# A change to a kernel

A Trainium2 kernel in raw Bass. Each change is traced through the code before it is run; then its result is given, and at the end why.

## The inputs

From the reference program:

~~~python
D_MODEL = 1024
BATCH = 1
SEQ = 256
DEPTH = 2
HEAD_DIM = 64
MOBA_HEADS = 8
MOBA_BLOCK = 256
MOBA_TOPK = 3
SB_HEADS = 8
MLA_HEADS = 8
MLA_Q_LORA = 256
MLA_KV_LORA = 128
MLA_NOPE = 64
MLA_ROPE = 32
MLA_V = 64
MLA_QK = MLA_NOPE + MLA_ROPE
ROPE_THETA = 500000.0
PARTIAL_ROT = HEAD_DIM // 4
Q_BLOCK = 128
D_FF = 2816
N_BRANCH = 3
BRANCH_W = 512
N_SUB = 3
EPS = 1e-6
MOBA_W = MOBA_HEADS * HEAD_DIM
SB_W = SB_HEADS * HEAD_DIM
SPLIT_1 = 3 * MOBA_W
SPLIT_2 = SPLIT_1 + 3 * SB_W
SPLIT_3 = SPLIT_2 + MLA_Q_LORA
SPLIT_4 = SPLIT_3 + MLA_KV_LORA
SPLIT_5 = SPLIT_4 + MLA_ROPE
N_IN = SPLIT_5 + N_BRANCH * D_MODEL
ROPE_THETA_2 = 10000.0
NORM_EPS = 1e-6
BIG = 1e9
NSA_HEADS = 8
NSA_KV_GROUPS = 2
NSA_HEADS_PER_GROUP = NSA_HEADS // NSA_KV_GROUPS
CMP_BLOCK = 32
CMP_STRIDE = 16
CMP_HIDDEN = 256
SLC_BLOCK = 64
SLC_TOPK = 16
WINDOW = 512
NSA_WIDTH = NSA_HEADS * HEAD_DIM
NSA_KV_WIDTH = NSA_KV_GROUPS * HEAD_DIM
DIFF_HEADS = 4
DIFF_QK_WIDTH = DIFF_HEADS * 2 * HEAD_DIM
def setup_inputs(seed=0):
    out = dict(first_inputs(seed))
    for name, value in second_inputs(seed + 1).items():
        if name != "x":
            out[name + "_2"] = value
    return out
def setup_inputs(seed=0):
    import zlib
    import numpy as np
    out = dict(_drawn_inputs(seed))
    spreads = {}
    factors = {'mla_q_norm': 4.281,
     'cmp_pos_k_2': 25.289,
     'cmp_k_w2_2': 2.675,
     'cmp_pos_v_2': 5.178,
     'diff_lq1_2': 4.712,
     'diff_lk1_2': 8.0,
     'diff_lq2_2': 3.483,
     'diff_lk2_2': 8.0,
     'diff_subln_2': 4.208,
     'sgu_norm_2': 8.0,
     'b_merge_2': 8.0,
     'sgu_b_2': 3.443,
     'ffn_norm_2': 2.92}
    for name, (base, spread) in spreads.items():
        noise = np.random.default_rng([zlib.crc32(name.encode()), seed]).standard_normal(out[name].shape)
        drawn = base * np.exp(spread * noise) if base else spread * noise
        out[name] = __import__('jax').numpy.asarray(drawn.astype(out[name].dtype))
    for name, factor in factors.items():
        out[name] = (out[name] * factor).astype(out[name].dtype)
    return out
~~~

## The kernel

This version passes the check below. Parts that the changes do not touch are left out, as marked.

~~~python
import math
from collections import Counter
from contextlib import ExitStack, contextmanager
import numpy as np
import concourse.bass as bass
from concourse import mybir
F32 = mybir.dt.float32
F32R = mybir.dt.float32r
I32 = mybir.dt.int32
ALU = mybir.AluOpType
ACT = mybir.ActivationFunctionType
AX = mybir.AxisListType
P = 128
S = 256
# ... lines 15 to 122 left out
    def nth(self, name, n):
        assert n >= 1, (name, n)
        return self.sems[name], self.value(name, n)
    @contextmanager
    def loop(self, count, per):
        before = Counter(self.n)
        with self.eng.Fori(0, count) as turn:
            self.loops.append((turn, per))
            yield turn
            self.loops.pop()
        for name in set(self.n) | set(per):
            made = self.n[name] - before[name]
            assert made in (0, per.get(name, 0)), (name, made)
            if made or not self.loops:
                self.n[name] = before[name] + per.get(name, 0) * count
def build(nc, w, ada, xin, cin, posin, const_in, block1_in, par1_in, block2_in, norms2_in, final_in, out):
    ctx = ExitStack()
    with ctx:
        def sb(name, shape, dt=F32):
            return ctx.enter_context(nc.sbuf_tensor(name, [P] + list(shape), dt))
        raw = sb("raw", [RING, TW])
        whi = sb("whi", [RING, TW], F32R)
        wlo = sb("wlo", [RING, TW], F32R)
        x = sb("x", [2, D])
        hx = sb("hx", [2, KD, S], F32R)
        hhi, hlo = hx[:, 0, :, :], hx[:, 1, :, :]
        yhi = sb("yhi", [2, 4, S], F32R)
        ylo = sb("ylo", [2, 4, S], F32R)
        smallhi = sb("smallhi", [768], F32R)
        smalllo = sb("smalllo", [768], F32R)
        ff = sb("ff", [4, S])
        adat = sb("adat", [2, D])
        cact = sb("cact", [D])
        merged = sb("merged", [KD, S])
        set_a = sb("set_a", [20, S])
        set_b = sb("set_b", [12, S])
        bufA = sb("bufA", [2, 384])
        bufB = sb("bufB", [2, 384])
        bufC = sb("bufC", [2, 384])
        rstd = sb("rstd", [2, S])
        tables = sb("tables", [4, S])
        tables2 = sb("tables2", [2, S])
        const = sb("const", [N_CONST])
        blk = sb("blk", [max(N_BLOCK1, N_BLOCK2)])
        par1_all = sb("par1_all", [DEPTH * N_PAR1])
        par1 = sb("par1", [N_PAR1])
        norms2_all = sb("norms2_all", [DEPTH * 16])
        norms2 = sb("norms2", [16])
        r_sums = sb("r_sums", [2, 2])
        x_sums = sb("x_sums", [2, 2])
        part = sb("part", [4])
        r_res = sb("r_res", [2])
        r_x = sb("r_x", [2])
        modc = sb("modc", [3, 24])
        modf = sb("modf", [3, 24])
        adac = sb("adac", [3])
        nmax = sb("nmax", [2, 2])
        esum = sb("esum", [2, 2])
        rsum = sb("rsum", [2, 2])
        gts = sb("gts", [2, 24])
        hidT = sb("hidT", [2, 30])
        kcT = sb("kcT", [30])
        vcm = sb("vcm", [2, HD])
        cml = sb("cml", [3, 16])
        lam = sb("lam", [8])
        gate_b = sb("gate_b", [24])
        spare = sb("spare", [1])
        ps = ctx.enter_context(nc.psum_tensor("ps", [P, 8, 512], F32))
        def c(name, rows=P):
            a, b = CONSTS[name]
            return const[0:rows, a:b]
        def c1(name):
            a, b = BLOCK1[name]
            return blk[:, a:b]
        def c2(name):
            a, b = BLOCK2[name]
            return blk[:, a:b]
        def p1(name, i=0, n=None):
            a, b = PAR1[name]
            return par1[:, a + i:a + i + n] if n else par1[:, a:b]
        sq = set_a[:, 0:8, :]
        res = set_a[:, 0:8, :].rearrange("p (t c) s -> p t (c s)", t=2)
        unit_x = set_a[:, 8:16, :].rearrange("p (t c) s -> p t (c s)", t=2)
        g_row = set_b[:, 4:8, :].rearrange("p c s -> p (c s)")
        h32 = merged
        H_BANK = (6, 7, 0, 1)
        ACROSS = ((0, 0), (1, 0), (0, 1), (1, 1))
        ALONG = ((0, 0), (0, 1), (1, 0), (1, 1))
        final_row = adat[:, 0, :]
        ident = c("ident")
        stat = ps[:, 6, :].rearrange("p (c s) -> p c s", c=2)
        names = ["raw_full0", "raw_full1", "raw_full2", "hi_ready", "lo_ready", "tile_used",
                 "ada_full0", "ada_full1", "ada_used", "c_ready", "block1_over", "gt_ready", "first_used",
                 "x_ready", "sq_ready", "bank_done", "bsq_ready", "ga_rms", "gb_rms", "xsq_ready", "x_rms", "u_ready", "u1_ready", "tr_ready",
                 "gcol_ready", "grow_out", "mods_ready", "stat_ready", "t2_ready", "hh_ready", "h_ready",
                 "sil_ready", "gu_free", "a_ready", "gb_ready", "ga_ready", "ub_ready", "ua_ready",
                 "pj_out", "rot_ready", "rope_done",
                 "s_ready", "sm_ready", "e_ready", "p_ready", "t_ready", "pt_ready", "o_ready",
                 "yhi_ready", "y_ready",
                 "z_ready", "zm_ready", "l_ready", "sp_ready", "r_ready", "arg_ready", "w_ready",
                 "kr_ready", "m_free", "mh_ready", "ml_ready",
                 "aux_ready", "aux_out", "xb_ready", "cl_ready", "cs_ready", "cx_ready", "cp_ready",
                 "ct_ready", "ct_out", "rstd_ready", "vsum_ready", "ug_ready", "vr_ready", "oh_ready", "ol_ready",
                 "vs_ready", "sg_ready", "gh_pre", "gh_ready", "gl_ready", "lam_pre", "lam_exp",
                 "ang_ready", "tab_ready", "mix_done", "part_ready",
                 "xb32_ready", "hx_ready", "vq_ready", "odt_ready", "wt_ready"]
        sems = {n: ctx.enter_context(nc.semaphore(n)) for n in names}
        s_load = ctx.enter_context(nc.semaphore("s_load"))
        s_x = ctx.enter_context(nc.semaphore("s_x"))
        s_first = [ctx.enter_context(nc.semaphore(f"s_first{i}")) for i in range(4)]
        s_c = ctx.enter_context(nc.semaphore("s_c"))
        s_const = ctx.enter_context(nc.semaphore("s_const"))
        s_pos = ctx.enter_context(nc.semaphore("s_pos"))
        s_blk1 = ctx.enter_context(nc.semaphore("s_blk1"))
        s_blk2 = ctx.enter_context(nc.semaphore("s_blk2"))
        s_fnorm = ctx.enter_context(nc.semaphore("s_fnorm"))
        s_final = ctx.enter_context(nc.semaphore("s_final"))
        s_out = ctx.enter_context(nc.semaphore("s_out"))
        block = ctx.enter_context(nc.Block())
        def q_moba(h, lo, hi):
            return set_a[64 * (h % 2):64 * (h % 2) + 64, h // 2, lo:hi]
        def k_moba(h, lo, hi):
            return set_a[64 * (h % 2):64 * (h % 2) + 64, 4 + h // 2, lo:hi]
        va = set_a[:, 8:12, :].rearrange("p (t c) s -> p t (c s)", t=2)
        vb = set_b[:, 8:12, :].rearrange("p (t c) s -> p t (c s)", t=2)
        vm = set_a[:, 16:20, :].rearrange("p (t c) s -> p t (c s)", t=2)
        def q_sb(h, lo, hi):
            return set_b[64 * (h % 2):64 * (h % 2) + 64, h // 2, lo:hi]
        def k_sb(h, lo, hi):
            return set_b[64 * (h % 2):64 * (h % 2) + 64, 4 + h // 2, lo:hi]
        def q_mla(h, lo, hi):
            return set_a[0:MLA_QK, h, lo:hi]
        def k_mla(h, lo, hi):
            return set_a[0:MLA_QK, 8 + h, lo:hi]
        pos_in = bufC[:, 0, 0:S].bitcast(I32)
        cq_raw = set_a[:, 12:15, :]
        kr = merged[64:96, 7, :]
        gs = ff[:, :, :]
        a32 = ff[:, 2:4, :]
        gate_sum = set_b[:, 0:2, :]
        up_sum = set_b[:, 2:4, :]
        x2 = set_a[:, 16:20, :].rearrange("p (i g) s -> p i g s", i=2)
        v_slc = set_a[:, 12:14, :]
        v_win = set_a[:, 14:16, :]
        def q_nsa(u, lo, hi):
            h = u // 2
            return set_a[64 * (h % 2):64 * (h % 2) + 64, 4 + h // 2, lo:hi]
        def k_nsa(u, lo, hi):
            h = u // 2
            return set_a[64 * (h % 2):64 * (h % 2) + 64, 8 + 2 * (u % 2) + h // 4, lo:hi]
        pcT = merged[0:N_CMP, :, :].rearrange("p a (b t) -> p (a b) t", b=2)
        od = set_a[:, 8:12, :]
        odt = set_a[:, 12:16, :]
        sq_od = set_a[:, 16:20, :]
        u_act = set_a[:, 0:4, :]
        vg = set_a[:, 4:8, :].rearrange("p (t c) s -> p t (c s)", t=2)
        hid = bufC[0:32, 0, 0:256]
        gT = bufC[0:32, 1, 0:256]
        xb32 = bufA[:, :, :].rearrange("p a b -> p (a b)")[:, 0:480]
        cmpl = bufB[:, 0, 0:240]
        first_ada = [raw[:, i // 2, (i % 2) * D:(i % 2 + 1) * D] for i in range(6)]
        first_ada += [t.rearrange("p a s -> p (a s)") for t in
                      (set_b[:, 0:4, :], set_b[:, 4:8, :], set_b[:, 8:12, :], set_a[:, 8:12, :], set_a[:, 12:16, :],
                       set_a[:, 16:20, :], merged[:, 0:4, :], merged[:, 4:8, :], ff[:, :, :])]
        first_ada += [adat[:, 1, :]]
        class Instance:
            def __init__(self, q, k, units, scale, turns, values, pair_units, rows, double_turn, fused=False):
                self.q, self.k, self.units, self.scale = q, k, units, scale
                self.turns, self.values, self.pair_units = turns, values, pair_units
                self.rows, self.double_turn, self.fused = rows, double_turn, fused
        def head_values(v, h, kb):
            return v[:, kb, HD * h:HD * h + HD]
        moba = Instance(q_moba, k_moba, 8, HD ** -0.5, 8, lambda u, kb: head_values(va, u, kb), 2,
                        lambda u: (64 * (u % 2), 64 * (u % 2) + 64), True)
        mla = Instance(q_mla, k_mla, 8, MLA_QK ** -0.5, 8, lambda u, kb: head_values(vm, u, kb), 2,
                       lambda u: (64 * (u % 2), 64 * (u % 2) + 64), False)
# ... lines 299 to 304 left out
        def _(sp):
# ... lines 306 to 316 left out
                    sp.wait_ge(sems["lo_ready"], turn * RING + j + 1)
                    sp.dma_start(raw[:, j, :], w[bass.ds(turn * RING + (RING + j), 1), :, :]
                                 .rearrange("a p n -> p (a n)")).then_inc(sems[f"raw_full{j}"], 16)
            for i in range(4):
                t, at = i // 2, slice(i % 2 * 512, i % 2 * 512 + 512)
                sp.wait_ge(s_final, i + 1)
                sp.dma_start(out[:, t, at], res[:, t, at]).then_inc(s_out, 16)
            sp.wait_ge(s_out, 64)
        @block.tensor
        def _(pe):
            T = Tally(pe, sems)
            mm = nc.tensor.matmul
            free6 = [None]
            fresh_h = [False]
            def blocks(out_ap, pairs, start=True, stop=True, skip=False):
                last = None
                for i, (sh, sl, mh, ml) in enumerate(pairs):
                    first, end = i == 0, i == len(pairs) - 1
                    mm(out_ap, sh, mh, start=start and first, stop=False, skip_group_check=skip)
                    mm(out_ap, sh, ml, start=False, stop=False, skip_group_check=skip)
                    last = mm(out_ap, sl, mh, start=False, stop=stop and end, skip_group_check=skip)
                return last
            def tile():
                slot = T.n["lo_ready"] % RING
                pe.wait_ge(*T.next("lo_ready"))
                return slot
            def wait_bank6():
                if free6[0]:
                    pe.wait_ge(*T.nth(*free6[0]))
            def open_fill():
                k = T.n["fills"]
                T.n["fills"] += 1
                if k >= 2:
                    pe.wait_ge(*T.nth("pj_out", k - 1))
                return 4 + k % 2
            def features(bank, slot, width=256, nk=KD, chunks=2):
                if fresh_h[0]:
                    for k in range(KD):
                        pe.wait_ge(*T.next("h_ready"))
                        for i in range(chunks):
                            col = k * width + i * P
                            last = blocks(ps[:, bank, i * S:(i + 1) * S],
                                          [(whi[:, slot, col:col + P], wlo[:, slot, col:col + P],
                                            hhi[:, k, :], hlo[:, k, :])],
                                          start=(k == 0 and i == 0), stop=(k == KD - 1), skip=True)
                    fresh_h[0] = False
                    return last
                for i in range(chunks):
                    last = blocks(ps[:, bank, i * S:(i + 1) * S],
                                  [(whi[:, slot, k * width + i * P:k * width + (i + 1) * P],
                                    wlo[:, slot, k * width + i * P:k * width + (i + 1) * P],
                                    hhi[:, k, :], hlo[:, k, :]) for k in range(nk)])
                return last
            def tokens(bank, slot):
                for t in range(2):
                    last = blocks(ps[:, bank, t * S:(t + 1) * S],
                                  [(hhi[:, k, t * P:(t + 1) * P], hlo[:, k, t * P:(t + 1) * P],
                                    whi[:, slot, k * S:(k + 1) * S], wlo[:, slot, k * S:(k + 1) * S])
                                   for k in range(KD)])
                return last
            def project(kind):
                slot = tile()
# ... lines 379 to 384 stand in the diff
                        pe.wait_ge(*T.next("u1_ready" if (t, c_) == (1, 0) else "u_ready"))
                        for m in range(4 * c_, 4 * c_ + 4):
                            at = (m % 2) * S + t * P
                            last = nc.tensor.transpose(ps[:, H_BANK[m // 2], at:at + P],
                                                       unit_x[:, t, m * P:(m + 1) * P], ident)
                            if t and m % 2:
                                last.then_inc(*T.counts("tr_ready"))
            def gate_row(i):
                pe.wait_ge(*T.next("gcol_ready"))
                for m in range(KD):
                    last = nc.tensor.transpose(ps[:, 4 + m // 4, m % 4 * P:(m % 4 + 1) * P],
                                               modf[:, i, 16 + m:17 + m].broadcast_to([P, P]), ident)
                last.then_inc(*T.counts("grow_out"))
            def wait_h(n):
                pe.wait_ge(*T.next("h_ready", n))
            def rotate(perm, src, out_ap):
                wait_bank6()
                k = T.n["rot_ready"]
                if k >= 1:
                    pe.wait_ge(*T.nth("rope_done", k))
                mm(out_ap, perm, src, start=True, stop=True).then_inc(*T.counts("rot_ready"))
                free6[0] = ("rope_done", T.n["rot_ready"])
            def aux(emit):
                wait_bank6()
                emit().then_inc(*T.counts("aux_ready"))
                free6[0] = ("aux_out", T.n["aux_ready"])
            def scores(ins, u):
                k = T.n["s_ready"]
                if u >= 2:
                    pe.wait_ge(*T.nth("sm_ready", k - 1))
                bank = k % 2
                mm(ps[:, bank, 0:128], ins.q(u, 0, 128), ins.k(u, 0, 128), start=True, stop=True)
                mm(ps[:, bank, 128:384], ins.q(u, 128, 256), ins.k(u, 0, 256), start=True, stop=True)\
                    .then_inc(*T.counts("s_ready"))
            def turn(ins, u):
                k = T.n["t_ready"]
                pe.wait_ge(*T.next("p_ready"))
                back = 1 if ins.double_turn else 0
                if u > back:
                    pe.wait_ge(*T.nth("pt_ready", k - back))
                bank = 7 if ins.double_turn and u % 2 else 2
                src = bufB[:, 0 if ins.fused else u % 2, :]
                for i in range(3):
                    last = nc.tensor.transpose(ps[:, bank, i * P:(i + 1) * P], src[:, i * P:(i + 1) * P], ident)
                last.then_inc(*T.counts("t_ready"))
            def weigh(ins, u, before=None):
                per = ins.pair_units
                if u % per == 0:
                    k = T.n["pairs"]
                    T.n["pairs"] += 1
                    if k >= 1:
                        pe.wait_ge(*T.nth("y_ready", k))
                pe.wait_ge(*T.next("pt_ready"))
                a, b = ins.rows(u)
                o = ps[a:b, 3, 0:S]
                pT = bufC[:, u % 2, :]
                first = True
                if before:
                    before(o)
                    first = False
                if per == 4 and u % 2:
                    first = False
                mm(o, ins.values(u, 0), pT[:, 0:256], start=first, stop=False, skip_group_check=True)
                mm(o[:, 128:256], ins.values(u, 1), pT[:, 256:384], start=False, stop=True, skip_group_check=True)\
# ... lines 449 to 464 left out
            def sticks(beside):
                for s in range(HEADS + 3):
                    if s < HEADS:
# ... lines 468 to 470 left out
                        mm(ps[:, k % 2, 0:256], k_sb(s, 0, 128), q_sb(s, 0, 256), start=True, stop=True)
                        mm(ps[:, k % 2, 256:384], k_sb(s, 128, 256), q_sb(s, 128, 256), start=True, stop=True)\
                            .then_inc(*T.counts("z_ready"))
                    beside(s)
                    if 1 <= s <= HEADS:
                        u = s - 1
                        pe.wait_ge(*T.next("sp_ready"))
                        if u >= 1:
                            pe.wait_ge(*T.nth("arg_ready", T.n["r_ready"]))
                        sp_ = bufB[:, u % 2, :]
                        mm(ps[:, 2, 0:256], c1("neg_lower"), sp_[:, 0:256], start=True, stop=False,
                           skip_group_check=True)
                        mm(ps[:, 2, 128:256], c1("neg_ones"), sp_[:, 256:384], start=False, stop=True,
                           skip_group_check=True)
                        mm(ps[:, 2, 256:384], c1("neg_lower"), sp_[:, 256:384], start=True, stop=True,
                           skip_group_check=True).then_inc(*T.counts("r_ready"))
                    if s >= 3:
                        u = s - 3
                        if u % 2 == 0:
                            k = T.n["pairs"]
                            T.n["pairs"] += 1
                            if k >= 1:
                                pe.wait_ge(*T.nth("y_ready", k))
                        pe.wait_ge(*T.next("w_ready"))
                        a = HD * (u % 2)
                        o = ps[a:a + HD, 3, 0:S]
                        mm(o, vb[:, 0, HD * u:HD * u + HD], bufC[:, u % 2, 0:256], start=True, stop=False,
                           skip_group_check=True)
                        mm(o[:, 128:256], vb[:, 1, HD * u:HD * u + HD], bufC[:, u % 2, 256:384], start=False,
                           stop=True, skip_group_check=True).then_inc(*T.counts("o_ready"))
            def merge_gate():
                project("features")
            def merge_branch(n):
                slot = tile()
                k = T.n["merges"]
                T.n["merges"] += 1
                if k >= 1:
                    pe.wait_ge(*T.nth("m_free", k))
                for i in range(4):
                    last = blocks(ps[:, 6 + i // 2, (i % 2) * S:(i % 2 + 1) * S],
                                  [(whi[:, slot, kk * 512 + i * P:kk * 512 + (i + 1) * P],
                                    wlo[:, slot, kk * 512 + i * P:kk * 512 + (i + 1) * P],
                                    yhi[:, n % 2, kk, :], ylo[:, n % 2, kk, :]) for kk in range(4)])
                last.then_inc(*T.counts("tile_used"))
                free6[0] = ("m_free", T.n["merges"])
            def wait_pairs():
                pe.wait_ge(*T.nth("y_ready", T.n["pairs"]))
            def output_projection(gate=None):
                def rows(slot, lower, c, t):
                    return blocks(ps[:, 2 * t + c, :],
                                  [(hhi[:, 4 * lower + k, t * P:(t + 1) * P], hlo[:, 4 * lower + k, t * P:(t + 1) * P],
                                    whi[:, slot, k * 512:(k + 1) * 512], wlo[:, slot, k * 512:(k + 1) * 512])
                                   for k in range(4)], start=(lower == 0), stop=(lower == 1))
                pe.wait_ge(*T.next("ml_ready"))
                for c_ in range(2):
                    slot = tile()
                    rows(slot, 0, c_, 0)
                    rows(slot, 0, c_, 1).then_inc(*T.counts("tile_used"))
                pe.wait_ge(*T.next("ml_ready"))
                pe.wait_ge(*T.nth("pj_out", T.n["fills"]))
                wait_bank6()
                if gate is not None:
                    gate_row(gate)
                for c_ in range(2):
# ... lines 535 to 541 stand in the diff
                for i, k in order:
                    if fresh_h[0] and i == 0:
                        pe.wait_ge(*T.next("h_ready"))
                    col = k * 256 + i * P
                    mm(ps[:, bank + i, :].rearrange("p (a s) -> p a s", a=2), whi[:, slot, col:col + P],
                       hx[:, :, k, :], start=(k == 0), stop=False)
                    last = mm(ps[:, bank + i, 0:S], wlo[:, slot, col:col + P], hhi[:, k, :],
                              start=False, stop=(k == KD - 1))
                fresh_h[0] = False
                return last
            def gate_up():
                n = T.n["g_chunks"]
                T.n["g_chunks"] += 1
                for bank, summed in ((4, "ga_ready"), (6, "ua_ready")):
                    slot = tile()
                    if n >= 1:
                        pe.wait_ge(*T.nth(summed, n))
                    features_wide(bank, slot).then_inc(*T.counts("tile_used"))
            def down(parity, first=False, end=False, gate=None):
                slot = tile()
                pe.wait_ge(*T.next("a_ready"))
                if gate is not None:
                    gate_row(gate)
                for c_, t in ((0, 0), (1, 0), (0, 1), (1, 1)):
                        last = blocks(ps[:, 2 * t + c_, :],
                                      [(yhi[:, parity, cc, t * P:(t + 1) * P], ylo[:, parity, cc, t * P:(t + 1) * P],
                                        whi[:, slot, cc * D + c_ * 512:cc * D + (c_ + 1) * 512],
                                        wlo[:, slot, cc * D + c_ * 512:cc * D + (c_ + 1) * 512]) for cc in range(2)],
                                      start=first, stop=end, skip=True)
                        if end and not (t and c_):
                            last.then_inc(*T.counts("bank_done"))
                last.then_inc(*T.counts("tile_used"))
            def ffn(gate=None):
                gate_up()
                gate_up()
                down(0, first=True)
                with T.loop((NJ - 3) // 2, FFN_BODY):
                    for parity in (1, 0):
                        gate_up()
                        down(parity)
# ... lines 582 to 588 stand in the diff
            with T.loop(DEPTH, LAYER1):
                fresh_h[0] = True
                ffn(0)
                fresh_h[0] = True
                free6[0] = None
                for i in range(4):
                    project("features")
                    if i:
                        pe.wait_ge(*T.nth("pj_out", T.n["fills"] - 1))
                        rotate(c1("perm_moba"), set_a[:, 2 * i - 2:2 * i, :], ps[:, 6, :])
                project("tokens")
                pe.wait_ge(*T.nth("pj_out", T.n["fills"] - 1))
                rotate(c1("perm_moba"), set_a[:, 6:8, :], ps[:, 6, :])
                project("tokens")
                pe.wait_ge(*T.nth("pj_out", T.n["fills"]))
                pe.wait_ge(*T.nth("rope_done", T.n["rot_ready"]))
                def beside_moba(s):
                    if s < 4:
                        project("features")
                    elif s < 6:
                        project("tokens")
                    elif s == 6:
                        project("features")
                    elif s == 7:
                        slot = tile()
                        features(open_fill(), slot, width=128, chunks=1).then_inc(*T.counts("tile_used"))
                attend(moba, beside_moba)
                pe.wait_ge(*T.nth("pj_out", T.n["fills"]))
                def rotate_q(i):
                    rotate(c1("perm_mla")[64:96, 64:128], set_a[64:96, 2 * i:2 * i + 2, :], ps[64:128, 6, :])
                def beside_sticks(s):
                    if s == 0:
                        slot = tile()
                        bank = open_fill()
                        blocks(ps[0:96, bank, 0:S], [(whi[:, slot, k * 96:(k + 1) * 96],
                                                      wlo[:, slot, k * 96:(k + 1) * 96],
                                                      hhi[:, k, :], hlo[:, k, :]) for k in range(KD)])\
                            .then_inc(*T.counts("tile_used"))
                        wait_bank6()
                        pe.wait_ge(*T.next("sq_ready", 2))
                        mm(stat[:, 0, :], c1("inv256"), sq[:, 0, :], start=True, stop=False)
                        mm(stat[:, 0, :], c1("inv256"), sq[:, 1, :], start=False, stop=True)
                        mm(stat[:, 1, :], c1("inv128"), sq[:, 2, :], start=True, stop=True)\
                            .then_inc(*T.counts("stat_ready"))
                        free6[0] = None
                    elif s in (1, 3, 6, 7):
                        merge_gate()
                        if s == 3:
                            rotate_q(0)
                    elif s == 2:
                        slot = tile()
                        wait_h(3)
                        for i in range(4):
                            bank = open_fill()
                            for j in range(2):
                                col = (2 * i + j) * MLA_QK
                                last = blocks(ps[0:96, bank, j * S:(j + 1) * S],
                                              [(whi[:, slot, k * 768 + col:k * 768 + col + MLA_QK],
                                                wlo[:, slot, k * 768 + col:k * 768 + col + MLA_QK],
                                                smallhi[:, k * S:(k + 1) * S], smalllo[:, k * S:(k + 1) * S])
                                               for k in range(2)])
                            last.then_inc(*T.counts("tile_used" if i == 3 else "part_ready"))
                        pe.wait_ge(*T.nth("pj_out", T.n["fills"] - 4))
                        rotate(c1("perm_mla")[64:96, 64:128], kr, ps[64:128, 6, 0:S])
# ... lines 653 to 698 left out
            with T.loop(DEPTH, LAYER2) as layer:
# ... lines 700 to 718 left out
                def gates_by_token():
                    for t in range(2):
                        last = mm(ps[:, 6, t * 32:t * 32 + 24], gT[0:24, t * P:(t + 1) * P],
# ... lines 722 to 725 left out
                for kind in range(2):
# ... lines 727 to 737 left out
                    def hidden_by_feature():
                        for k in range(2):
                            last = mm(ps[:, 6, k * 32:k * 32 + 30], hid[0:30, k * P:(k + 1) * P],
# ... lines 741 to 744 left out
                    def second_layer():
                        if kind == 0:
                            for k in range(2):
                                last = mm(ps[:, 6, 0:30], c2("w2k")[:, k * P:(k + 1) * P], hidT[:, k, :],
                                          start=(k == 0), stop=(k == 1))
                            return last
                        for g in range(G):
                            for k in range(2):
                                last = mm(ps[0:N_CMP, 6, g * HD:(g + 1) * HD], hidT[:, k, g * N_CMP:(g + 1) * N_CMP],
# ... lines 754 to 757 left out
                for h in range(HEADS):
                    a = HD * (h % 2)
                    for t in range(2):
                        col = (h - h % 2 + t) * N_CMP
                        last = mm(ps[:, 6 + h % 2, col:col + N_CMP], set_a[a:a + HD, h // 2, t * P:(t + 1) * P],
# ... lines 763 to 784 left out
                def compressed(u):
# ... lines 786 to 788 left out
                    return lambda o: mm(o, vcm[0:N_CMP, h // 4, :], pcT[:, 2 * h:2 * h + 2, :]
# ... lines 790 to 810 left out
                for i in range(2):
                    pe.wait_ge(*T.next("sq_ready"))
                    for j in range(2):
                        last = mm(ps[:, 6 + i, j * S:(j + 1) * S], c2("inv128"), sq_od[:, 2 * i + j, :],
# ... lines 815 to 819 left out
                for g in range(4):
                    for n in range(2):
                        last = mm(ps[:, g // 2, (g % 2) * S + n * P:(g % 2) * S + (n + 1) * P],
# ... lines 823 to 839 left out
        def _(act):
# ... lines 841 to 864 left out
            def squares(src, n, ready, dst=None):
                for j in range(n // 2):
                    if ready:
                        act.wait_ge(*T.next(ready))
                    A((sq if dst is None else dst)[:, 2 * j:2 * j + 2, :], src[:, 2 * j:2 * j + 2, :], ACT.Square)\
# ... lines 870 to 926 left out
            def sublayer_begin(gain, shift=None, new_gain=True):
                if new_gain:
                    act.wait_ge(*T.next("mods_ready"))
                for m in range(KD):
# ... lines 931 to 933 left out
                    if shift is None:
# ... lines 935 to 995 left out
            def gate(i, columns, later):
# ... lines 997 to 1005 left out
            def merge_step(k, n, half, later=False):
                if k < 2:
                    c0 = n * KD + 4 * half + 2 * k
                    gate(k, gate_b[:, c0:c0 + 2], later)
# ... lines 1010 to 1015 left out
            def merged_part(half):
                act.wait_ge(*T.nth("m_free", T.n["gates"] // 2 - 1 + half))
                A(hhi[:, 4 * half:4 * half + 4, :], merged[:, 4 * half:4 * half + 4, :], ACT.Copy, scale=0.5)\
# ... lines 1019 to 1031 left out
            def last_tile_done(more):
                if more is None:
# ... lines 1034 to 1037 left out
            def ffn(plain, more=None):
# ... lines 1039 to 1051 left out
                with T.loop((NJ - 3) // 2, FFN_BODY):
                    for _ in range(2):
# ... lines 1054 to 1244 left out
        def _(v):
# ... lines 1246 to 1334 left out
            def sublayer_begin():
                for m in range(KD):
                    v.wait_ge(*T.next("t2_ready"))
                    nc.vector.tensor_copy(hhi[:, m, :], h32[:, m, :])
                    v.drain()
                    tt(hlo[:, m, :], h32[:, m, :], hhi[:, m, :].bitcast(F32), ALU.subtract)\
# ... lines 1341 to 1364 left out
            def norms(ins, u, factor):
# ... lines 1366 to 1369 left out
                if factor is not None:
# ... lines 1371 to 1449 left out
            def merged_part(half):
                v.wait_ge(*T.next("mh_ready"))
                a, b = 4 * half, 4 * half + 4
                stt(out=hlo[:, a:b, :], in0=merged[:, a:b, :], scalar=0.5, in1=hhi[:, a:b, :].bitcast(F32),
# ... lines 1454 to 1473 left out
            def last_tile_done(more):
                if more is None:
# ... lines 1476 to 1480 left out
            def ffn(ada_units=0, ada_if=None, after=lambda: None, more=None, plain=False):
# ... lines 1482 to 1486 left out
                def ada(step, turn=None, count=ada_units):
                    def units():
# ... lines 1489 to 1492 left out
                        if turn is not None:
# ... lines 1494 to 1496 left out
                    if ada_units == 0 or (ada_units == 2 and turn is None):
                        return
                    if ada_if is None:
# ... lines 1500 to 1731 left out
                tile_done(False)
                T.n["pj_out"] += 1
                def beside_nsa(s):
                    if s in (3, 5, 7, 9):
                        q_ = set_b[:, s - 3:s - 1, :]
                        rope(q_, q_, rot6, over(cos2, 2), over(sin2, 2), rstd[:, :, :])
                        tile_done(False)
                        T.n["pj_out"] += 1
                def branch_gate(u):
                    return gts[:, :, 3 * (u // 2) + 1 + u % 2]
                attend(nsa, 0, beside_nsa, branch_gate)
                def beside_diff(s):
                    if s < 4:
                        tile_done(False)
                        T.n["pj_out"] += 1
                    elif s < 10:
                        merge_step((s - 4) % 3, 0, (s - 4) // 3)
                attend(diff, 1, beside_diff)
                v.wait_ge(*T.next("vq_ready"))
                tt(rsum[:, 0, :], esum[:, :, 0], esum[:, :, 1], ALU.add).then_inc(*T.counts("vsum_ready"))
                T.n["sq_ready"] += 2
                split_low()
                for i in range(2):
                    root()
                    for j in range(2):
                        tt(odt[:, 2 * i + j, :], od[:, 2 * i + j, :], rstd[:, j, :], ALU.mult)\
                            .then_inc(*T.counts("odt_ready"))
                v.wait_ge(*T.next("vr_ready"))
                for t in range(2):
                    last = ts(vg[:, t, :], vg[:, t, :], rsum[:, 0, t:t + 1], None, ALU.mult)
                last.then_inc(*T.counts("vs_ready"))
                for i in range(4):
                    v.wait_ge(*T.next("oh_ready"))
                    last = stt(out=ylo[:, 1, i, :], in0=odt[:, i, :], scalar=lam[:, 5:6],
                               in1=yhi[:, 1, i, :].bitcast(F32), op0=ALU.mult, op1=ALU.subtract)
                last.then_inc(*T.counts("ol_ready"))
                v.wait_ge(*T.next("sg_ready"))
                sg = ps[:, 0:2, :].rearrange("p b (g s) -> p (b g) s", g=2)
                for g in range(4):
                    stt(out=set_b[:, g, :].rearrange("p (n t) -> p n t", n=2),
                        in0=sg[:, g, :].rearrange("p (n t) -> p n t", n=2), scalar=c2("sgu_norm")[:, g:g + 1],
                        in1=over(c2("sgu_b")[:, g * P:(g + 1) * P], 2), op0=ALU.mult, op1=ALU.add)
                v.drain()
                v.wait_ge(*T.next("ug_ready"))
                tt(set_b[:, 0:4, :], set_b[:, 0:4, :], u_act, ALU.mult).then_inc(*T.counts("gh_pre"))
                v.drain()
                for half in range(2):
                    for k in range(3):
                        merge_step(k, 1, half)
                    if half == 0:
                        v.wait_ge(*T.next("gh_ready"))
                        tt(ylo[:, 0, :, :], set_b[:, 0:4, :], yhi[:, 0, :, :].bitcast(F32), ALU.subtract)\
                            .then_inc(*T.counts("gl_ready"))
                last_merge()
                v.nop().then_inc(*T.counts("mix_done"))
                output_projection(True)
                sublayer_begin()
                ffn(more=layer < DEPTH - 1, plain=True)
            v.drain()
            v.wait_ge(s_fnorm, 16)
            v.wait_ge(*T.nth("u1_ready", T.n["u_ready"] // 3))
            for t in range(2):
                for c_ in range(2):
                    tt(res[:, t, side(c_)], unit_x[:, t, side(c_)], final_row[:, side(c_)], ALU.mult).then_inc(s_final, 1)
        @block.gpsimd
        def _(g):
            g.dma_start(par1_all[:, :], par1_in).then_inc(s_load, 16)
            g.dma_start(norms2_all[:, :], norms2_in[:, 0:16 * DEPTH]).then_inc(s_load, 16)
            g.dma_start(tables[:, :, :], block1_in[:, N_BLOCK1:N_BLOCK1 + 4 * S]
                        .rearrange("p (a s) -> p a s", a=4)).then_inc(s_blk1, 16)
            g.dma_start(blk[:, 0:N_BLOCK1], block1_in[:, 0:N_BLOCK1]).then_inc(s_blk1, 16)
            g.wait_ge(sems["first_used"], 16)
            for i in range(2):
                g.dma_start(adat[:, i, :], ada[16 + i]).then_inc(sems[f"ada_full{i}"], 16)
            with g.Fori(0, (ADA_UNITS - 16) // 2 - 1) as turn:
                for i in range(2):
                    g.wait_ge(sems["ada_used"], turn * 2 + i + 1)
                    g.dma_start(adat[:, i, :], ada[bass.ds(turn * 2 + (18 + i), 1), :, :]
                                .rearrange("a p n -> p (a n)")).then_inc(sems[f"ada_full{i}"], 16)
            g.wait_ge(sems["ada_used"], ADA_UNITS - 16)
            g.dma_start(final_row, final_in.partition_broadcast(P)).then_inc(s_fnorm, 16)
            g.wait_ge(sems["block1_over"], 1)
            for l in range(DEPTH):
                if l:
                    g.wait_ge(sems["mix_done"], l)
                g.dma_start(blk[:, 0:N_BLOCK2], block2_in[l]).then_inc(s_blk2, 16)
                g.wait_ge(s_blk2, 16 * (l + 1))
                wt = c2("sgu_wT").rearrange("p (g t) -> p g t", g=4)
                g.affine_select(out=wt, in_=wt, compare_op=ALU.is_ge, fill=0.0, base=0, pattern=[[0, 4], [1, P]],
                                channel_multiplier=-1).then_inc(sems["wt_ready"], 1)
PI2 = (6.28125, 2029.0 / 2 ** 20, 2 * math.pi - 6.28125 - 2029.0 / 2 ** 20)
ROUND = 1.5 * 2.0 ** 23
def constants():
    f = np.float32
    c = np.zeros((P, N_CONST), f)
    i = np.arange(P)
    def put(into, table, name, value):
        a, b = table[name]
        into[:, a:b] = value
    put(c, CONSTS, "ident", np.eye(P))
    put(c, CONSTS, "inv1024", 1.0 / D)
    put(c, CONSTS, "eps", EPS)
    mask = np.zeros((P, S), f)
    mask[:, P:] = np.where(i[None, :] <= i[:, None], 0.0, NEG)
    put(c, CONSTS, "negmask", mask)
    ends = 16 * np.arange(N_CMP) + 31
    seen = np.concatenate([ends[None, :] <= (i[:, None] + t * P) for t in range(2)], axis=1)
    put(c, CONSTS, "cmask", np.where(seen, 0.0, NEG))
    put(c, CONSTS, "cmask01", seen.astype(f))
    half = HD // 2
    inv = (f(10000.0) ** (-np.arange(half, dtype=f) / f(half))).astype(f)
    put(c, CONSTS, "invf", inv[i % half][:, None])
    put(c, CONSTS, "rsign", np.where(i % HD < half, -1.0, 1.0)[:, None])
    put(c, CONSTS, "lam_init", np.array([v for l in range(DEPTH)
                                         for v in (0.8 - 0.6 * math.exp(-0.3 * l), 1 - (0.8 - 0.6 * math.exp(-0.3 * l)))]))
    b1 = np.zeros((P, N_BLOCK1 + 4 * S), f)
    def swap(size, start, halfrot):
        m = np.zeros((P, P), f)
        for p in range(P):
            q = p % size - start
            if 0 <= q < 2 * halfrot:
                m[p + halfrot if q < halfrot else p - halfrot, p] = 1.0
        return m
    def rotation(n_rot, size, start):
        h = n_rot // 2
        fr = np.power(f(500000.0), -np.arange(0, n_rot, 2, dtype=f) / f(n_rot)).astype(f)
        ang = (np.arange(S, dtype=f)[:, None] * fr[None, :]).astype(f)
        cos, sin = np.cos(ang).astype(f).T, np.sin(ang).astype(f).T
        ct, st = np.ones((P, S), f), np.zeros((P, S), f)
        for p in range(P):
            q = p % size - start
            if 0 <= q < n_rot:
# ... lines 1864 to 1990 left out
~~~

## The check

Each version is built for the chip and then run in the instruction-level simulator with its race detector on. The run must end, and the outputs must be finite and agree with the reference within bounds. A version can fail by a data race, a semaphore race, a deadlock, NaN or inf, wrong values, a read of memory that it has not written, or a refusal by the build. The simulator fills memory that was never written with NaN and refuses most reads of bytes that still belong to an earlier tile.

## Change 1, to the kernel above

~~~diff
--- before.py
+++ after.py
@@ -379,6 +379,10 @@
                 bank = open_fill()
                 last = features(bank, slot) if kind == "features" else tokens(bank, slot)
                 last.then_inc(*T.counts("tile_used"))
+            def keep_busy(n, bank):
+                for _ in range(n):
+                    mm(ps[:, bank, :], hhi[:, 0, 0:P], hhi[:, 0:2, :].rearrange("p k s -> p (k s)"),
+                       start=True, stop=True)
             def turn_rows():
                 for t in range(2):
                     for c_ in range(2):
@@ -535,7 +539,9 @@
                     slot = tile()
                     rows(slot, 1, c_, 0).then_inc(*T.counts("bank_done"))
                     rows(slot, 1, c_, 1).then_inc(*T.counts("tile_used"))
+                keep_busy(14 if gate is not None else 5, 7)
                 turn_rows()
+                keep_busy(5, 2)
             def features_wide(bank, slot):
                 order = [(i, k) for k in range(KD) for i in range(2)] if fresh_h[0] else \
                     [(i, k) for i in range(2) for k in range(KD)]
@@ -582,7 +588,9 @@
                 gate_up()
                 down(1)
                 down(0, end=True, gate=gate)
+                keep_busy(14, 7)
                 turn_rows()
+                keep_busy(5, 2)
             pe.wait_ge(s_const, 16)
             pe.wait_ge(s_blk1, 32)
             turn_rows()
~~~

### Trace

1. The hunks, in order.
- `keep_busy(n, bank)` is new. It issues n matmuls with stationary `hhi[:, 0, 0:P]` and moving `hhi[:, 0:2, :]` flattened, output `ps[:, bank, :]`, with no wait and no increment.
- `output_projection` gets 14 or 5 such matmuls into bank 7 before `turn_rows()`, and 5 into bank 2 after it.
- `ffn` gets 14 into bank 7 after `down(0, end=True, gate=gate)`, and 5 into bank 2 after `turn_rows()`.
- The opening `turn_rows()` before the loops is unchanged.

2. Are the operands legal? `hhi` is `hx[:, 0, :, :]`, F32R, [128, 8, 256]. The stationary slice is 128x128. The moving slice is k = 0..1, two adjacent rows of 256, so 512 contiguous columns. The output is 512 fp32 = 2048 bytes, one bank. The Trainium skill's PSUM page allows exactly that much per matmul. `features_wide` already streams 512 columns of `hx`. No SBUF is added. Legal.

3. Does bank 7 still hold unread data in `ffn`? `gate_up` fills banks 6 and 7 for "up". The final `down` waits `T.next("a_ready")`. The activation feeding `yhi` and `ylo` is built from gate and up sums, so a reader of bank 7 must have finished before its value can be signalled. The producer lines of `a_ready` are left out. `gate_row` writes banks 4 and 5 and `down` writes 0 to 3, so neither is touched. No visible conflict.

4. Does bank 7 hold unread data in `output_projection`? `merge_branch` writes banks 6 and 7 and sets `free6[0] = ("m_free", T.n["merges"])`. The projection runs `wait_bank6()` and waits both `ml_ready` before its second half. The merge output has been consumed by then. The later `turn_rows` transposes into bank 7 follow on the same queue, where the PSUM page says matmuls complete in program order.

5. Is bank 2 free after `turn_rows`? Bank 2 is `2 * t + c` for t = 1, c = 0. `turn_rows` waits `u1_ready` at (t, c_) = (1, 0) and `u_ready` at (1, 1). Normalised `unit_x` row t = 1 needs the whole row, hence the sums out of banks 2 and 3. The transposes go to `H_BANK = (6, 7, 0, 1)`, never 2. Later users of bank 2 start on PE after these matmuls. Closed, as far as the printed lines reach.

6. Are `hhi[:, 0:2, :]` bytes stable before `turn_rows`? In `ffn` they hold the sublayer's h; in the projection they hold the merged halves, already waited for through `ml_ready`. The next rewriter is the Vector `sublayer_begin`, which needs the coming transposes. The 14 or 5 early reads are older on PE than the transposes that raise `tr_ready`. Ordered.

7. Are they stable after `turn_rows`? Its order is (0,0), (0,1), (1,0), (1,1). At t = 1, c_ = 0, m runs 4*0 to 3: m = 1 raises `tr_ready`, m = 3 raises it again. At c_ = 1, m = 5 and m = 7 raise it. So the first of four increments, covering m = 0 and 1, is made six transposes before the end. The five added matmuls come after all four.

8. Who consumes these banks? The scalar-engine `sublayer_begin` loops `for m in range(KD)` and the Vector one does `v.wait_ge(*T.next("t2_ready"))` then `nc.vector.tensor_copy(hhi[:, m, :], h32[:, m, :])`. For m = 0 it overwrites `hhi[:, 0, :]`, both the stationary and half the moving operand of `keep_busy`; m = 1 overwrites the other half.

9. Could something hold Vector back until the five reads finish? `keep_busy` carries no `then_inc`. The next PE increment comes from work that waits `h_ready`, downstream of this very write. A wait for it in the left-out scalar lines would be circular. `mods_ready` concerns modulation columns, raised before or beside. Every PE signal that can precede the m = 0 write is `tr_ready` or older, and all of those come before `keep_busy`. The read and the write are therefore unordered.

10. Does it overlap in time too? Five 512-column matmuls last about a microsecond or more, while bank 6 is released six transposes before they begin, so the Vector copy can land in the middle. The results in bank 2 are thrown away, so values would not suffer; only the access pair matters.

11. Weighing: bank 7 and bank 2 close on consumer waits, and shapes are legal. The post-transpose reads of `hhi` against Vector's rewrite stand unordered after the first `ffn`, on every schedule. The forecast is a data race on `hx`.

Verdict before the run: it fails with a data race (chance of passing: 5 in 100).

### Result

The version failed with a data race.

~~~text
RaceCondition: Single-core race (core 0)
WRITE(hx) without proper synchronization with prior op READ(hx) which is PE instruction #1027, but this WRITE is only synchronized with PE instructions through #1016.
Prior Instruction I-769 :  PE Matmult out=[dt.float32@ps_set+1024:[[4096, 128], [1, 512]]] in=[dt.float32r@hx_set:[[4096, 128], [1, 512]], dt.float32r@hx_set:[[4096, 128], [1, 128]]] start_tensor_calc=True stop_tensor_calc=True tile_size=(128, 128) tile_position=(0, 0) 
Current Instruction I-9863 : DVE TensorCopy wait:S[t2_ready]>=R[DVE_tmp_9860] out=[dt.float32r@hx_set:[[4096, 128], [1, 256]]] in=[dt.float32@merged_set:[[2048, 128], [1, 256]]] 
~~~

## Trying a fix

Step 9 found it: PE #1027, the last bank-2 matmul (`ps_set+1024`), reads `hx`; the DVE TensorCopy is ordered only through #1016. One repair is to use operands nobody rewrites: `ident`, loaded under `s_const`. Both `keep_busy(5, 2)` calls share the slip.

~~~diff
--- before.py
+++ after.py
@@ -380,6 +380,9 @@
                 last = features(bank, slot) if kind == "features" else tokens(bank, slot)
                 last.then_inc(*T.counts("tile_used"))
-            def keep_busy(n, bank):
+            def keep_busy(n, bank, steady=False):
                 for _ in range(n):
+                    if steady:
+                        mm(ps[:, bank, 0:P], ident, ident, start=True, stop=True)
+                        continue
                     mm(ps[:, bank, :], hhi[:, 0, 0:P], hhi[:, 0:2, :].rearrange("p k s -> p (k s)"),
                        start=True, stop=True)
@@ -542,5 +545,5 @@
                 keep_busy(14 if gate is not None else 5, 7)
                 turn_rows()
-                keep_busy(5, 2)
+                keep_busy(20, 2, True)
             def features_wide(bank, slot):
                 order = [(i, k) for k in range(KD) for i in range(2)] if fresh_h[0] else \
@@ -591,5 +594,5 @@
                 keep_busy(14, 7)
                 turn_rows()
-                keep_busy(5, 2)
+                keep_busy(20, 2, True)
             pe.wait_ge(s_const, 16)
             pe.wait_ge(s_blk1, 32)
~~~

After the transposes the tensor engine no longer reads `hx`, so the Vector copies meet only reads older than `tr_ready`. Twenty 128-column matmuls keep the 2560 streamed columns and stay inside bank 2. No semaphore count or space changes. What remains is that left-out lines read bank 2 or 7 later than traced, most likely in `output_projection`, which the stopped run may never have reached. The odds favour a pass. Chance of passing: 84 in 100.

The patched version passed the check.

The run confirms that no race remains in the simulator, in `ffn` or `output_projection`; the patched version was not run on a chip. The patch cures the fault: the matmuls after `turn_rows()` no longer touch `hhi`, and no wait is added. It gives up their F32R operands and 512-column form. That nobody rewrites `ident` was a guess at left-out lines. The hunks were not tested singly.

## Why change 1 failed

A write must be ordered after every earlier read of its bytes, and a wait on an increment covers only what came before that increment. Before the change, the reads of `hhi` preceded the transposes that raise `tr_ready`.

On a chip the torn read would only feed bank 2, which the printed users overwrite with `start=True` or transposes before any read. The code therefore points to an objection of the checker only (not run).

The trace in hindsight. The forecast was right. Steps 7 to 9 decided it, and they hold.

Steps 3, 5 and 9 rested on left-out lines: the producers of `a_ready` and `u_ready`, and the scalar code that raises `t2_ready`. For step 9 the first result settles it. In the patched version the fillers before `turn_rows()` still write all 512 columns of bank 7 and still read `hhi`, so the doubts of steps 3, 4 and 6 close in the simulator. The fillers after it write only the first 128 columns of bank 2, but still that bank, so step 5 closes there too. Whether the `ffn` call or the `output_projection` call was hit is not named by the message.

To carry over. When an instruction is added behind the last increment that a later writer waits for, check who next rewrites its operands. Discarding the output does not order the reads.
